# A change to a kernel

A Trainium2 kernel in Tile for eight cores. Each change is traced through the code before it is run; then its result is given, and at the end why.

## The inputs

From the reference program:

~~~python
D_MODEL = 1024
BATCH = 1
SEQ = 1024
DEPTH = 2
HEAD_DIM = 64
GRID_W = 64
NA_HEADS = 4
SW_HEADS = 6
SW_KV_HEADS = 2
AX_HEADS = 6
AX_KV_HEADS = 2
MIX_WIDTH = (NA_HEADS + SW_HEADS + AX_HEADS) * HEAD_DIM
NA_WIN_ROWS = 8
NA_WIN_COLS = 16
SW_RADIUS = 128
BLOCK = 128
T5_BUCKETS = 32
T5_MAX_DIST = 128
ROPE_THETA = 10000.0
FFN_HIDDEN = ((8 * D_MODEL + 3 * 256 - 1) // (3 * 256)) * 256
IN_SPLITS = (NA_HEADS * HEAD_DIM, NA_HEADS * HEAD_DIM, NA_HEADS * HEAD_DIM,
             SW_HEADS * HEAD_DIM, SW_KV_HEADS * HEAD_DIM, SW_KV_HEADS * HEAD_DIM,
             AX_HEADS * HEAD_DIM, AX_KV_HEADS * HEAD_DIM, AX_KV_HEADS * HEAD_DIM)
IN_WIDTH = sum(IN_SPLITS)
GROUP_WIDTHS = (NA_HEADS * HEAD_DIM, SW_HEADS * HEAD_DIM, AX_HEADS * HEAD_DIM)
EPS = 1e-6
NEG_INF = -1e30
kernel_name = "hybrid_parallel_heads_encoder"
_drawn_inputs = setup_float32
def setup_float32(seed: int = 0) -> dict:
    key = jax.random.key(0)
    ks = jax.random.split(key, 18)
    D = D_MODEL
    L = DEPTH
    F = FFN_HIDDEN
    def nrm(k, shape, scale):
        return jax.random.normal(k, shape, jnp.float32) * scale
    return {
        "x": nrm(ks[0], (BATCH, SEQ, D), 1.0),
        "c": nrm(ks[1], (BATCH, D), 1.0),
        "w_mod": nrm(ks[2], (L, D, 6 * D), 0.5 * D ** -0.5),
        "b_mod": nrm(ks[3], (L, 6 * D), 0.01),
        "g_attn": 1.0 + nrm(ks[4], (L, D), 0.01),
        "w_in": nrm(ks[5], (L, D, IN_WIDTH), D ** -0.5),
        "rpb_na": nrm(ks[6], (L, NA_HEADS, 2 * NA_WIN_ROWS - 1, 2 * NA_WIN_COLS - 1), 0.1),
        "sink_sw": nrm(ks[7], (L, SW_HEADS), 0.5),
        "t5_table": nrm(ks[8], (T5_BUCKETS, SW_HEADS), 0.1),
        "gq_ax": 1.0 + nrm(ks[9], (L, HEAD_DIM), 0.01),
        "gk_ax": 1.0 + nrm(ks[10], (L, HEAD_DIM), 0.01),
        "g_group": 1.0 + nrm(ks[11], (L, MIX_WIDTH), 0.01),
        "w_o": nrm(ks[12], (L, MIX_WIDTH, D), MIX_WIDTH ** -0.5),
        "g_ffn": 1.0 + nrm(ks[13], (L, D), 0.01),
        "w_gu": nrm(ks[14], (L, D, 2 * F), D ** -0.5),
        "w_down": nrm(ks[15], (L, F, D), F ** -0.5),
        "g_final": 1.0 + nrm(ks[16], (D,), 0.01),
    }
def setup_float32(seed=0):
    import zlib
    import numpy as np
    out = dict(_drawn_inputs(seed))
    spreads = {}
    factors = {'g_attn': 8.0,
     'rpb_na': 6.647,
     'sink_sw': 8.0,
     't5_table': 7.348,
     'gq_ax': 8.0,
     'gk_ax': 8.0,
     'g_group': 8.0,
     'g_ffn': 8.0,
     'g_final': 5.791}
    for name, (base, spread) in spreads.items():
        noise = np.random.default_rng([zlib.crc32(name.encode()), seed]).standard_normal(out[name].shape)
        drawn = base * np.exp(spread * noise) if base else spread * noise
        out[name] = __import__('jax').numpy.asarray(drawn.astype(out[name].dtype))
    for name, factor in factors.items():
        out[name] = (out[name] * factor).astype(out[name].dtype)
    return out
def setup_inputs():
    return {k: jnp.asarray(v).astype(jnp.bfloat16) for k, v in setup_float32(0).items()}
~~~

## The kernel

This version passes the check below. Parts that the changes do not touch are left out, as marked.

~~~python
import math
import numpy as np
import concourse.bass as bass
from concourse import mybir
from concourse import replica_groups as rg
from concourse.libnrt import PhysicalAddress
from concourse.expressions import smax, smin
F16 = mybir.dt.float16
BF = mybir.dt.bfloat16
F32 = mybir.dt.float32
I32 = mybir.dt.int32
ACT = mybir.ActivationFunctionType
ALU = mybir.AluOpType
AXL = mybir.AxisListType
NEG = -1e30
WINDOW = 1700000
EPS = 1e-6
GROUPS = [list(range(8))]
CORES = ("core_a", "core_b", "hbm")
P = 128
def input_shard_spec():
    return {
        "x": (None, CORES, None),
        "c": (None, CORES),
        "w_mod": (None, CORES, None),
    }
def _t5_onehot():
    rel = np.arange(383, -384, -1)
    n = np.abs(rel)
    nf = np.maximum(n, 8).astype(np.float32)
    large = 8 + (np.log(nf / np.float32(8)) / np.float32(math.log(16.0)) * np.float32(8)).astype(np.int32)
    for edge, val in ((16, 10), (32, 12), (64, 14), (128, 16)):
        large[n == edge] = val
    large = np.minimum(large, 15)
    bucket = (rel > 0) * 16 + np.where(n < 8, n, large)
    oh = np.zeros((33, 768), np.float32)
    for i, r in enumerate(rel):
        oh[bucket[i] if abs(r) <= 128 else 32, i] = 1.0
    return oh
def _na_mask():
    m = np.full((8, P, 10, 64), NEG, np.float32)
    for c in range(8):
        s = min(max(c - 2, 0), 3)
        for q in range(P):
            r, cq = 2 * c + q // 64, q % 64
            rs = min(max(r - 4, 0), 8)
            cs = min(max(cq - 8, 0), 48)
            m[c, q, rs - 2 * s : rs - 2 * s + 8, cs : cs + 16] = 0.0
    return m.reshape(8 * P, 640)
def _rope():
    t = np.arange(1024)
    freqs = (10000.0 ** (-np.arange(0, 32, 2, dtype=np.float32) / 32)).astype(np.float32)
    out = np.zeros((1024, 2, 2, 2, 16), np.float32)
    for a, pos in enumerate((t // 64, t % 64)):
        ang = pos.astype(np.float32)[:, None] * freqs
        out[:, 0, a, 0] = out[:, 0, a, 1] = np.cos(ang)
        out[:, 1, a, 0] = -np.sin(ang)
        out[:, 1, a, 1] = np.sin(ang)
    return out.reshape(1024, 128)
def kernel(tc, ins, outs):
    nc = tc.nc
    import ml_dtypes
    out = outs[0]
    pid = nc.gpsimd.partition_id()
    sel = np.zeros((P, P + 16), np.float32)
    for p in range(P):
        sel[p, p] = 1.0
        sel[p, P + p % 16] = 1.0
    c_id = nc.inline_tensor(sel, name="k_ident")
    c_rope = nc.inline_tensor(_rope(), name="k_rope")
    c_mask = nc.inline_tensor(_na_mask().astype(ml_dtypes.bfloat16), name="k_namask")
    c_oh = nc.inline_tensor(_t5_onehot().astype(ml_dtypes.bfloat16), name="k_t5oh")
    d_sw = nc.dram_tensor("d_sw", [6, 768], BF)
    d_na = nc.dram_tensor("d_na", [8, 1280], BF)
    from contextlib import ExitStack
    with ExitStack() as es:
        cst = es.enter_context(tc.sbuf_pool(name="cst", bufs=1))
        wp = es.enter_context(tc.sbuf_pool(name="wp", bufs=10))
        act = es.enter_context(tc.sbuf_pool(name="act", bufs=1))
        sm = es.enter_context(tc.sbuf_pool(name="sm", bufs=2))
        pp = es.enter_context(tc.sbuf_pool(name="pp", bufs=4))
        pTp = es.enter_context(tc.sbuf_pool(name="pTp", bufs=3))
        s1 = es.enter_context(tc.sbuf_pool(name="s1", bufs=1))
        psS = es.enter_context(tc.psum_pool(name="psS", bufs=2))
        psT = es.enter_context(tc.psum_pool(name="psT", bufs=2))
        psO = es.enter_context(tc.psum_pool(name="psO", bufs=2))
        sync_dep = mybir.DependencyInfo(mybir.DependencyClass.Sync, mybir.DependencyReason.DATA)
        stream = []
        def wdma(out_, in_, after=None):
            n = out_.nbytes()
            if n > 800000:
                h = out_.shape[1] // 2
                wdma(out_[:, 0:h], in_[:, 0:h], after)
                return wdma(out_[:, h:], in_[:, h:], after)
            d = nc.sync.dma_start(out=out_, in_=in_)
            if after is not None:
                tc.add_manual_dep(d.ins, after.ins.name, sync_dep, reason="the send goes first")
            flight = n
            for prev, pn in reversed(stream):
                flight += pn
                if flight > WINDOW:
                    tc.add_manual_dep(d.ins, prev.ins.name, sync_dep, reason="weight window")
# ... lines 103 to 106 left out
        def behind(ins, *prev):
            for p_ in prev:
                tc.add_manual_dep(ins.ins, p_.ins.name, no_sync, reason="issue order")
            return ins
        ccol = cst.tile([P, 1], BF, name="ccol")
        nc.scalar.dma_start(out=ccol[:], in_=ins["c"][:, :].rearrange("o p -> p o"))
        idsel = cst.tile([P, P + 16], F32, name="idsel")
        nc.sync.dma_start(out=idsel[:], in_=c_id[:, :])
        identf = idsel[:, 0:P]
        self_ = idsel[:, P : P + 16]
        warm = cst.tile([P, 512], BF, name="warm")
        nc.vector.memset(warm[:], 0.0)
        def warmup(n, *after, sync=None, tag="S"):
            ps = (psS if tag == "S" else psT).tile([P, 512], F32, name="ps_warm", tag=tag)
            for i in range(n):
                m = nc.tensor.matmul(ps[:], lhsT=warm[:, 0:128], rhs=warm[:], start=True, stop=True)
                behind(m, *after)
                if sync is not None and i == 0:
                    tc.add_manual_dep(m.ins, sync.ins.name, sync_dep, reason="warm up later")
            return m
        wm0 = wp.tile([P, 4096], BF, name="wm0", tag="w")
        wdma(wm0[:, 0:2048], ins["w_mod"][0, :, 0:2048])
        xb = cst.tile([P, 1024], BF, name="xb")
        wdma(xb[:], ins["x"][0, :, :])
        cond = cst.tile([P, 1], F32, name="cond")
        junk0 = cst.tile([P, 1], F32, name="junk0")
        table0 = nc.scalar.activation(junk0[:], warm[:, 0:1], ACT.Silu)
        rows = cst.tile([48, P], BF, name="rows")
        brows = cst.tile([96, P], BF, name="brows")
        row_loads = [nc.scalar.dma_start(out=brows[:], in_=ins["b_mod"][:, :].rearrange("l (k p) -> (l k) p", p=P))]
        for i, nm in enumerate(("g_attn", "g_ffn", "g_group")):
            row_loads.append(
                nc.scalar.dma_start(
                    out=rows[16 * i : 16 * i + 16, :], in_=ins[nm][:, :].rearrange("l (k p) -> (l k) p", p=P)
                )
            )
        behind(row_loads[0], table0)
        silu0 = nc.scalar.activation(cond[:], ccol[:], ACT.Silu)
        cond2 = cst.tile([P, 2], F16, name="cond2")
        nc.vector.tensor_copy(cond2[:, 0:1], cond[:])
        cond_ready = nc.vector.tensor_tensor(cond2[:, 1:2], cond[:], cond2[:, 0:1], op=ALU.subtract)
        setup = wp.tile([P, 4096], BF, name="setup", tag="w")
        oh = setup[0:33, 0:768]
        nc.sync.dma_start(out=oh, in_=c_oh[:, :])
        rp = setup[0:8, 1536:2001]
        nc.sync.dma_start(out=rp, in_=ins["rpb_na"][:, :, :, :].rearrange("l h a c -> (l h) (a c)"))
        rope = cst.tile([P, 2, 64], F32, name="rope")
        nc.gpsimd.dma_start(out=rope[:].rearrange("p a b -> p (a b)"), in_=c_rope[bass.ds(pid * P, P), :])
        gqk = cst.tile([P, 2, 2, 64], BF, name="gqk")
        nc.gpsimd.dma_start(out=gqk[:, 1, :, :], in_=ins["gk_ax"][:, :].partition_broadcast(P))
        t5 = cst.tile([33, 6], BF, name="t5")
        nc.vector.memset(t5[:], NEG)
        behind(nc.scalar.dma_start(out=t5[0:32, :], in_=ins["t5_table"][:, :]), silu0)
        nc.gpsimd.dma_start(out=gqk[:, 0, :, :], in_=ins["gq_ax"][:, :].partition_broadcast(P))
        def load_win(l):
            w = ins["w_in"]
            ch = []
            for spans in (((1152, 1408), (1792, 2048)), ((1408, 1792),), ((256, 768),), ((768, 1152),), ((0, 256),)):
                t = wp.tile([P, 8, sum(b - a for a, b in spans)], BF, name="w_in", tag="w")
                o = 0
                for a, b in spans:
                    wdma(t[:, :, o : o + b - a], w[l, :, a:b].rearrange("(k p) n -> p k n", p=P))
                    o += b - a
                ch.append(t)
            return ch
        def load_wo(l, after):
            ch = []
            for i in range(2):
                t = wp.tile([P, 8, 512], BF, name="w_o", tag="w")
                wdma(t[:], ins["w_o"][l, :, 512 * i : 512 * i + 512].rearrange("(k p) n -> p k n", p=P), after)
                ch.append(t)
            return ch
        def load_gu(l, j):
            t = wp.tile([P, 8, 2, 256], BF, name="w_gu", tag="w")
            for i in range(2):
                wdma(
                    t[:, :, i, :],
                    ins["w_gu"][l, :, 2816 * i + 256 * j : 2816 * i + 256 * j + 256].rearrange("(k p) n -> p k n", p=P),
                )
            return t
        def load_down(l, j):
            n = min(4, 22 - 4 * j)
            t = wp.tile([P, 4, 1024], BF, name="w_dn", tag="w")
            wdma(
                t[:, 0:n, :], ins["w_down"][l, 512 * j : 512 * j + 128 * n, :].rearrange("(k p) n -> p k n", p=P)
            )
            return t
        ident = cst.tile([P, P], F16, name="ident")
        nc.vector.tensor_copy(ident[:], identf)
        identb = cst.tile([P, P], BF, name="identb")
        nc.vector.tensor_copy(identb[:], identf)
        mhalf = cst.tile([P, 8], F32, name="mhalf")
        nc.vector.memset(mhalf[:], -0.5)
        x = act.tile([P, 1024], F32, name="x")
        modcol = cst.tile([P, 96], F32, name="modcol")
        gemvs, evacs, evacs_act = [], [], []
        def gemv(wts, after=None, read_after=()):
            ps = psO.tile([P, 512], F32, name="ps_gemv", tag="O")
            o = 0
            for wt, n in wts:
                for b in range(n):
                    m = nc.tensor.matmul(
                        ps[:, o : o + 2], lhsT=wt[:, 128 * b : 128 * b + 128], rhs=cond2[:], start=True, stop=True
                    )
                    if after is not None and b == 0:
                        behind(m, after)
                    o += 2
            n = o // 2
            part = s1.tile([P, 80], F32, name="part")
            v = ps[:, 0:o].rearrange("p (n two) -> p n two", two=2)
            hi = s1.tile([P, 80], F32, name="part_hi")
            h_ = nc.vector.tensor_copy(hi[:, 0:n], v[:, :, 0])
            if after is not None:
                behind(h_, *(read_after or (evacs[-1],)))
            nc.vector.tensor_tensor(part[:, 0:n], hi[:, 0:n], v[:, :, 1], op=ALU.add)
            return part
        sends, tfs = [], []
        def gather_parts(part, ng):
            send = cst.tile([16, ng, P], F32, name=f"msend{ng}")
            for a in range(0, ng, 4):
                n = min(4, ng - a)
                pt = psT.tile([P, 512], F32, name="ps_tf", tag="T")
# ... lines 229 to 237 left out
            return send, cst.tile([P, ng, P], F32, name=f"mrecv{ng}")
        folds, affs = [], []
        def fold(recv, ng, dst, after=None, summed_after=()):
            ps = psT.tile([P, 512], F32, name="ps_fold", tag="T")
            for g in range(ng):
                folds.append(
                    nc.tensor.matmul(
                        ps[:, 16 * g : 16 * g + 16], lhsT=recv[:, g, :], rhs=self_, start=True, stop=True
                    )
                )
                if after is not None:
                    behind(folds[-1], after)
            end = dst + 16 * ng
            behind(
                nc.vector.tensor_tensor(modcol[:, dst:end], ps[:, 0 : 16 * ng], bcols[:, dst:end], op=ALU.add),
                *summed_after,
            )
        aff = cst.tile([P, 2, 2, 8], F32, name="aff")
        def make_aff(l, f):
            sc = 48 * l + 24 * f + 8
            affs.append(
                nc.vector.scalar_tensor_tensor(
                    out=aff[:, l, f, :],
                    in0=modcol[:, sc : sc + 8],
                    scalar=1.0,
                    in1=gcols[:, 16 * f + 8 * l : 16 * f + 8 * l + 8],
                    op0=ALU.add,
                    op1=ALU.mult,
                )
            )
        warmup(9)
        part = gemv([(wm0, 16)])
        send0, recv0 = gather_parts(part, 1)
        ps = psT.tile([P, 1024], BF, name="ps_t", tag="T")
        tr_a = nc.tensor.transpose(ps[:, 0:48], rows[:], identb[0:48, 0:48])
        gcols = cst.tile([P, 48], F32, name="gcols")
        nc.vector.tensor_copy(gcols[:], ps[:, 0:48])
        ps = psT.tile([P, 1024], BF, name="ps_t", tag="T")
        tr_b = nc.tensor.transpose(ps[:, 0:96], brows[:], identb[0:96, 0:96])
        bcols = cst.tile([P, 96], F32, name="bcols")
        nc.vector.tensor_copy(bcols[:], ps[:, 0:96])
        behind(tr_a, tfs[0])
        behind(tr_b, tfs[0])
        with tc.collective(replica_groups=GROUPS, shared_outs=[recv0[:]], sems=1) as cc:
# ... lines 282 to 284 left out
            cc.wait_inc(cc.sems[0], inc, acquire=[recv0[:]])
        fold(recv0, 1, 0)
        make_aff(0, 0)
        warmup(13, tfs[0], tr_b)
        win0 = load_win(0)
        s_blk = smin(smax(pid - 2, 0), 3)
        w_blk = smin(smax(pid - 1, 0), 5)
        bsw = cst.tile([P, 6, 384], BF, name="bsw")
        mna = cst.tile([P, 640], BF, name="mna")
        bna = cst.tile([64, 2, 4, 704], BF, name="bna")
        def bias_vectors(after):
            swv = setup[0:6, 768:1536]
            for i, n in ((0, 512), (512, 256)):
                ps = psT.tile([P, 512], F32, name="ps_t5", tag="T")
# ... lines 299 to 310 left out
            )
            nc.scalar.dma_start(out=d_na[:, :], in_=rt_)
        def bias_tables(after):
            ld = nc.gpsimd.dma_start(
                out=bsw[:],
                in_=bass.AP(d_sw, 0, [[1, 128], [768, 6], [1, 640]])[
                    :, :, bass.ds((smin(pid, 1) + smax(pid - 6, 0)) * 128, 384)
                ],
            )
            behind(ld, after)
        def na_tables(after):
            ld = nc.gpsimd.dma_start(out=mna[:], in_=c_mask[bass.ds(pid * P, P), :])
            behind(ld, after)
            ld = nc.gpsimd.dma_start(
                out=bna[:].rearrange("p l h k -> p (l h) k"),
                in_=bass.AP(d_na, 1, [[1, 64], [1280, 8], [1, 1216]])[
                    :, :, bass.ds((smin(pid, 2) + smax(pid - 5, 0)) * 128, 704)
                ],
            )
            return behind(ld, after)
        sinkb = cst.tile([P, 2, 6], BF, name="sinkb")
        nsink = cst.tile([P, 2, 6], F32, name="nsink")
        sinkf = cst.tile([P, 2, 6], F32, name="sinkf")
        gfin = cst.tile([P, 1024], BF, name="gfin")
        gfrow = cst.tile([8, P], BF, name="gfrow")
        def sinks(after):
            behind(nc.vector.tensor_scalar(nsink[:], sinkb[:], -1.0, None, op0=ALU.mult), after)
            behind(nc.vector.tensor_copy(sinkf[:], sinkb[:]), after)
        parted = sends[0]
        rt = cst.tile([P, 2, 2, 2, 64], F32, name="rt")
        for i in (1, 0):
            scale = 0.125 if i == 0 else 1.0
            g4 = gqk[:, i, :, :].rearrange("p l (a h c) -> p (l a) h c", a=2, h=2)
            for cs in range(2):
                t4 = rope[:, cs, :].rearrange("p (a h c) -> p a h c", a=2, h=2)
                for l in range(2):
                    o4 = rt[:, l, i, cs, :].rearrange("p (a h c) -> p a h c", a=2, h=2)
                    if cs == 0:
                        behind(
                            nc.vector.scalar_tensor_tensor(
                                out=rt[:, l, i, cs, :], in0=rope[:, cs, :], scalar=scale, in1=gqk[:, i, l, :],
                                op0=ALU.mult, op1=ALU.mult,
                            ),
                            parted,
                        )
                        continue
                    for h in range(2):
                        behind(
                            nc.vector.scalar_tensor_tensor(
# ... lines 360 to 363 left out
                        )
        pows, hts = [], []
        sqh = cst.tile([P, 6, 65], F32, name="sqh")
        nc.vector.memset(sqh[:, :, 64:65], EPS)
        outg = {n: cst.tile([P, n + 1], F32, name=f"outg{n}") for n in (256, 384)}
        for n, o in outg.items():
            nc.vector.memset(o[:, n : n + 1], (EPS * n) ** 0.5)
        def rstd_of(ms, n, tag):
            r = sm.tile([P, 8], F32, name="r" + tag)
            pows.append(nc.gpsimd.tensor_tensor(r[:, 0:n], ms, mhalf[:, 0:n], op=ALU.pow))
            return r
        def row_rstd(src):
            ss = sm.tile([P, 2], F32, name="ssx")
            for i in range(2):
                junk = sm.tile([P, 512], BF, name="junk")
                nc.scalar.activation(junk[:], src[:, 512 * i : 512 * i + 512], ACT.Square, scale=1.0 / 32.0, accum_out=ss[:, i : i + 1])
            t = sm.tile([P, 1], F32, name="sst")
            nc.vector.tensor_scalar(t[:], ss[:, 0:1], ss[:, 1:2], EPS, op0=ALU.add, op1=ALU.add)
            return rstd_of(t[:], 1, "x")
        def modulated(l, f, src):
            r = row_rstd(src)
            hT = s1.tile([P, 8, P], F16, name="hT")
            for i in range(2):
                xr = sm.tile([P, 512], F16, name="xr")
                nc.vector.tensor_scalar(xr[:], src[:, 512 * i : 512 * i + 512], r[:, 0:1], None, op0=ALU.mult)
                pt = psT.tile([P, 4, P], F16, name="ps_h", tag="T")
                for k in range(4):
                    tr(pt[:, k, :], xr[:, 128 * k : 128 * k + 128])
                for k in range(4):
                    a = aff[:, l, f, 4 * i + k : 4 * i + k + 1]
                    b = modcol[:, 48 * l + 24 * f + 4 * i + k : 48 * l + 24 * f + 4 * i + k + 1]
                    if i == 0:
                        nc.scalar.activation(hT[:, 4 * i + k, :], pt[:, k, :], ACT.Identity, bias=b, scale=a)
                    else:
                        hts.append(
                            nc.vector.tensor_scalar(hT[:, 4 * i + k, :], pt[:, k, :], a, b, op0=ALU.mult, op1=ALU.add)
                        )
            return hT
        ORDER = (0, 4, 1, 5, 2, 6, 3, 7)
        def proj(ps, hT, w, after=None):
            for k in ORDER:
                m = nc.tensor.matmul(ps, lhsT=hT[:, k, :], rhs=w[:, k, :], start=(k == 0), stop=(k == 7))
                if after is not None:
                    behind(m, after)
            return m
        def norm_rope(l, i, src, nh, dst, eng=nc.vector, sums_after=(), scale_after=()):
            n = nh * 64
            def heads(t):
                return t.rearrange("p (r g) d -> p r g d", g=2) if len(src.shape) == 4 else t
            nc.scalar.activation(heads(sqh[:, 0:nh, 0:64]), src, ACT.Square, scale=0.125)
            ss = sm.tile([P, 8], F32, name="rss")
# ... lines 415 to 418 left out
            qn = s1.tile([P, 256], F32, name="rqn")
# ... lines 420 to 422 left out
            )
            behind(scaled, *scale_after)
            t1 = s1.tile([P, 256], F32, name="rt1")
            eng.tensor_tensor(
                t1[:, 0:n].rearrange("p (h d) -> p h d", d=64),
                qn[:, 0:n].rearrange("p (h d) -> p h d", d=64),
                rt[:, l, i, 0, :].unsqueeze(1).broadcast_to([P, nh, 64]),
                op=ALU.mult,
            )
            t2 = s1.tile([P, 256], F32, name="rt2")
            t5_ = t2[:, 0:n].rearrange("p (h a s c) -> p h a s c", a=2, s=2, c=16)
            q6 = qn[:, 0:n].rearrange("p (h a s c) -> p h a s c", a=2, s=2, c=16)
            s4 = rt[:, l, i, 1, :].rearrange("p (a s c) -> p a s c", a=2, s=2)
            for s in range(2):
                eng.tensor_tensor(
                    t5_[:, :, :, s, :], q6[:, :, :, 1 - s, :],
                    s4[:, :, s, :].unsqueeze(1).broadcast_to([P, nh, 2, 16]), op=ALU.mult,
                )
            return eng.tensor_tensor(dst, t1[:, 0:n], t2[:, 0:n], op=ALU.add)
        def tr(dst, src):
            return nc.tensor.transpose(dst, src, ident[:])
        gate = cst.tile([P, 4, 1024], F16, name="gate")
        bgate = cst.tile([16, 4, P], BF, name="bgate")
        def second_bias():
            nc.scalar.dma_start(out=gfrow[:], in_=ins["g_final"].rearrange("(j d) -> j d", d=P))
            nc.scalar.dma_start(out=sinkb[:], in_=ins["sink_sw"][:, :].partition_broadcast(P))
            for i in range(4):
                nc.scalar.dma_start(
                    out=bgate[:, i, :],
                    in_=ins["b_mod"][i // 2, 2048 * (1 + i % 2) : 2048 * (2 + i % 2)].rearrange("(j d) -> j d", d=P),
                )
        def second_load(after):
            wma = wp.tile([P, 4096], BF, name="wma", tag="w")
            wdma(wma[:], ins["w_mod"][0, :, 2048:6144])
            return [(wma, 32)]
        def third_load():
            wmb = wp.tile([P, 4096], BF, name="wmb", tag="w")
            wdma(wmb[:], ins["w_mod"][1, :, 0:4096])
            wmc = wp.tile([P, 4096], BF, name="wmc", tag="w")
            wdma(wmc[:, 0:2048], ins["w_mod"][1, :, 4096:6144])
            return [(wmb, 32), (wmc, 16)]
        def exchanged(part, ng):
            msend, mrecv = gather_parts(part, ng)
            with tc.collective(replica_groups=GROUPS, shared_outs=[mrecv[:]], sems=1) as cc:
                inc = cc.remote_dma_broadcast_einops(
                    mrecv[:], msend[:], remote_sem=cc.sems[0], repeat="R j g d -> S (R j) g d"
                )
                cc.wait_inc(cc.sems[0], inc, acquire=[mrecv[:]])
            return mrecv
        def gate_rows(recv, first, i, tag="O"):
            rowsum = cst.tile([16, 2, P], F16, name=f"rowsum{i}")
            ps = (psO if tag == "O" else psT).tile([P, 512], F32, name="ps_rows", tag=tag)
            nc.tensor.matmul(
                ps[0:16, 0:256], lhsT=self_, rhs=recv[:, first : first + 2, :].rearrange("p g d -> p (g d)"),
                start=True, stop=True,
            )
            nc.vector.tensor_tensor(
                rowsum[:].rearrange("p g d -> p (g d)"), ps[0:16, 0:256],
                bgate[:, 2 * i : 2 * i + 2, :].rearrange("p g d -> p (g d)"), op=ALU.add,
            )
            return rowsum
        def spread(dst, rows_, first, idn):
            n = rows_.shape[0]
            for i in range(2):
                pg = psO.tile([P, 512], F32, name="ps_gate", tag="O")
                for j in range(4):
                    r_ = first + 4 * i + j
                    nc.tensor.matmul(
                        pg[:, 128 * j : 128 * j + 128], lhsT=idn[0:n, r_ : r_ + 1].broadcast_to([n, P]),
                        rhs=rows_, start=True, stop=True,
                    )
                nc.scalar.copy(dst[:, 512 * i : 512 * i + 512], pg[:])
        pe_last = []
        def transposed(p, nb, on_act):
            pt = psT.tile([P, 8, P], F16, name="ps_pt", tag="T")
            for b in range(nb):
                last = tr(pt[:, b, :], p[:, 128 * b : 128 * b + 128])
            pe_last.append(last)
            pT = pTp.tile([P, 8, P], F16, name="pT")
            if on_act:
                e = nc.scalar.copy(pT[:, 0:nb, :], pt[:, 0:nb, :])
            else:
                e = nc.vector.tensor_scalar(
                    pT[:, 0:nb, :].bitcast(I32), pt[:, 0:nb, :].bitcast(I32), 0, None, op0=ALU.bitwise_or
                )
                (evacs_act if on_act else evacs).append(e)
            return pT
        yT = act.tile([P, 8, P], F16, name="yT")
        def finish_group(l, O, nh, den, blk0):
            n = nh * 64
            ri = sm.tile([P, 6], F32, name="ri")
            nc.vector.reciprocal(ri[:, 0:nh], den)
            o = outg[n]
            nc.vector.tensor_tensor(
                o[:, 0:n].rearrange("p (h d) -> p h d", d=64),
                O[:, 0:n].rearrange("p (h d) -> p h d", d=64),
                ri[:, 0:nh].unsqueeze(2).broadcast_to([P, nh, 64]),
                op=ALU.mult,
            )
            junk = sm.tile([P, 512], BF, name="junk")
            ss = sm.tile([P, 1], F32, name="ssg")
            nc.scalar.activation(junk[:, 0 : n + 1], o[:], ACT.Square, scale=n**-0.5, accum_out=ss[:])
            r = rstd_of(ss[:], 1, "g")
            y = sm.tile([P, 384], F16, name="yg")
            nc.vector.tensor_scalar(y[:, 0:n], o[:, 0:n], r[:, 0:1], None, op0=ALU.mult)
            return y
        def place_group(l, y, nh, blk0):
            nb = nh // 2
            pt = psT.tile([P, 8, P], F16, name="ps_pt", tag="T")
            for b in range(nb):
                tr(pt[:, b, :], y[:, 128 * b : 128 * b + 128])
            for b in range(nb):
                col = 32 + 8 * l + blk0 + b
                if nh == 6:
                    nc.scalar.mul(yT[:, blk0 + b, :], pt[:, b, :], gcols[:, col : col + 1])
                else:
                    nc.vector.tensor_scalar(
                        yT[:, blk0 + b, :], pt[:, b, :], gcols[:, col : col + 1], None, op0=ALU.mult
                    )
        def residual(ps, g, scale, src):
            tmp = s1.tile([P, 1024], F32, name="tmp", tag="tmp")
            for i in range(2):
                sl = slice(512 * i, 512 * i + 512)
                first = nc.vector.scalar_tensor_tensor(
                    out=tmp[:, sl], in0=ps[i][:], scalar=scale, in1=g[:, sl], op0=ALU.mult, op1=ALU.mult
                )
                if i == 1:
                    behind(first, done)
                done = nc.vector.tensor_tensor(x[:, sl], src[:, sl], tmp[:, sl], op=ALU.add)
            return done
        for l in range(2):
            win = win0 if l == 0 else load_win(1)
            hT = modulated(l, 0, xb if l == 0 else x)
            kv1 = s1.tile([P, 256], F16, name="kv1")
            kv2 = s1.tile([P, 768], F16, name="kv2")
            kt = s1.tile([P, 512], F16, name="kt")
            pA = psS.tile([P, 512], F32, name="ps_s", tag="S")
# ... lines 560 to 562 left out
            pt = psT.tile([P, 8, P], F16, name="ps_pt", tag="T")
            tr(pt[:, 0, :], kt[:, 0:128])
            nc.vector.tensor_copy(kv1[:, 0:128], pt[:, 0, :])
            every = act.tile([P, 8192], F16, name="every", tag="every")
            eax = every[:, 0:2048].rearrange("p (r f) -> p r f", r=8)
            eot = every[:, 2048:8192].rearrange("p (r f) -> p r f", r=8)
            with tc.collective(replica_groups=GROUPS, shared_outs=[every[:]], sems=2) as cc:
                incs = [cc.remote_dma_broadcast_einops(eax, kv1[:], remote_sem=cc.sems[0], repeat="R p f -> S p R f")]
                q = s1.tile([P, 1024], F16, name="q")
                pQ = psO.tile([P, 384], F32, name="ps_o", tag="O")
# ... lines 573 to 577 left out
                pB = psS.tile([P, 512], F32, name="ps_s", tag="S")
# ... lines 579 to 581 left out
                qT0 = s1.tile([P, 1, P], F16, name="qT0")
                pt = psT.tile([P, 8, P], F16, name="ps_pt", tag="T")
# ... lines 584 to 588 left out
                pt = psT.tile([P, 8, P], F16, name="ps_pt", tag="T")
# ... lines 590 to 599 left out
                pD = psO.tile([P, 384], F32, name="ps_o", tag="O")
                proj(pD[:], hT, win[3], last_b)
                pE = psT.tile([P, 256], F32, name="ps_e", tag="T")
# ... lines 603 to 605 left out
                for e_, sem, inc in zip((eax, eot), cc.sems, incs):
                    behind(cc.wait_inc(sem, inc, acquire=[e_]), pows[-1])
            qT1 = s1.tile([P, 2, P], F16, name="qT1")
            qT2 = s1.tile([P, 5, P], F16, name="qT2")
            def rest_of_q(kept):
                rest = norm_rope(
                    l, 0, qax[:, 1:3], 4, q[:, 128:384], nc.gpsimd, sums_after=(roped_q,), scale_after=(qT0_ready,)
                )
                pt = psT.tile([P, 8, P], F16, name="ps_pt", tag="T")
# ... lines 615 to 618 left out
                nc.scalar.mul(qsw, pD[:].rearrange("p (g r d) -> p g r d", g=2, r=3), 0.125)
                nc.scalar.mul(q[:, 768:1024], pE[:], 0.125)
                pt = psT.tile([P, 8, P], F16, name="ps_pt", tag="T")
                for r in range(5):
                    behind(tr(pt[:, r, :], q[:, 384 + 128 * r : 512 + 128 * r]), kept)
                nc.vector.tensor_copy(qT2[:], pt[:, 0:5, :])
                return rest
            def words(dst, src):
                return nc.gpsimd.tensor_copy(dst.bitcast(I32), src.bitcast(I32))
            def windows(after):
                ksw = s1.tile([P, 3, P], F16, name="ksw")
                first = words(ksw[:], eot[:, bass.ds(w_blk, 3), 0:128])
                behind(first, after)
                vsw = s1.tile([P, 3, P], F16, name="vsw")
                words(vsw[:], eot[:, bass.ds(w_blk, 3), 384:512])
                kna = s1.tile([P, 2, 5, P], F16, name="kna")
                for j in range(2):
                    words(
                        kna[:, j, :, :], eot[:, bass.ds(s_blk, 5), 128 + 128 * j : 256 + 128 * j]
                    )
                vna = s1.tile([P, 5, 256], F16, name="vna")
                last = words(vna[:], eot[:, bass.ds(s_blk, 5), 512:768])
                return ksw, vsw, kna, vna, last
            class G:
                pass
            def group(kind, nh, blk0):
                g_ = G()
                g_.kind, g_.nh, g_.blk0 = kind, nh, blk0
                g_.den = sm.tile([P, 6], F32, name="den" + kind)
                g_.nm = sm.tile([P, 6], F32, name="nm" + kind)
                g_.O = None
                return g_
            gax, gsw, gna = group("a", 6, 5), group("s", 6, 2), group("n", 4, 0)
            items = [(gax, 3 * g + r, r, g) for r in range(3) for g in range(2)]
            items += [(gsw, 3 * g + r, r, g) for r in range(3) for g in range(2)]
            items += [(gna, 2 * j + g, j, g) for j in range(2) for g in range(2)]
            def front(it):
                G_, h, r, g = it
                rows_ = slice(64 * g, 64 * g + 64)
                p = pp.tile([P, 1024], F16, name="p")
                nmh, rs = G_.nm[:, h : h + 1], G_.den[:, h : h + 1]
                if G_.kind == "a":
                    S = psS.tile([P, 1024], F32, name="ps_s", tag="S")
                    for i in range(2):
                        m = nc.tensor.matmul(
                            S[:, 512 * i : 512 * i + 512], lhsT=(qT0[rows_, 0, :] if r == 0 else qT1[rows_, r - 1, :]),
                            rhs=eax[rows_, 4 * i : 4 * i + 4, 0:128], start=True, stop=True,
                        )
                    qk.append(m)
# ... lines 668 to 670 left out
                sb = sm.tile([P, 640], F32, name="sb")
                if G_.kind == "s":
                    S = psS.tile([P, 512], F32, name="ps_s", tag="S")
                    n, bias_, lim = 384, bsw[:, h, ::-1], nsink[:, l, h : h + 1]
                    nc.tensor.matmul(S[:, 0:384], lhsT=qT2[rows_, r, :], rhs=ksw[rows_, :, :], start=True, stop=True)
                else:
                    S = psS.tile([P, 1024], F32, name="ps_s", tag="S")
                    n, bias_, lim = 640, mna[:], 3e38
                    for a, b in ((0, 4), (4, 5)):
                        for i in range(2):
                            nc.tensor.matmul(
                                S[64 * i : 64 * i + 64, 128 * a : 128 * b], lhsT=identb[0:64, 0:64],
                                rhs=bna[:, l, h, 64 * i + 640 - 128 * b : 64 * i + 640 - 128 * a][:, ::-1],
                                start=True, stop=False,
# ... lines 685 to 692 left out
            def middle(it, p, on_act):
                return transposed(p, {"a": 8, "s": 3, "n": 5}[it[0].kind], on_act)
            def back(it, pT):
                G_, h, r, g = it
                if G_.O is None:
                    G_.O = psO.tile([P, 512], F32, name="ps_o", tag="O")
                nb = {"a": 8, "s": 3, "n": 5}[G_.kind]
                for b in range(nb):
                    v = {
                        "a": lambda: eax[:, b, 128 + 64 * g : 192 + 64 * g],
                        "s": lambda: vsw[:, b, 64 * g : 64 * g + 64],
                        "n": lambda: vna[:, b, 64 * h : 64 * h + 64],
                    }[G_.kind]()
                    nc.tensor.matmul(
                        G_.O[:, 64 * h : 64 * h + 64], lhsT=pT[:, b, :], rhs=v, start=(b == 0), stop=(b == nb - 1)
                    )
            def finish(G_):
                if G_.kind == "s":
                    es_ = sm.tile([P, 6], F32, name="es")
                    nc.vector.tensor_tensor(es_[:], G_.nm[:], sinkf[:, l, :], op=ALU.add)
                    nc.scalar.activation(es_[:], es_[:], ACT.Exp)
                    nc.vector.tensor_tensor(G_.den[:], G_.den[:], es_[:], op=ALU.add)
                G_.y = finish_group(l, G_.O, G_.nh, G_.den[:, 0 : G_.nh], G_.blk0)
            exps, trs, todo, qk = {}, {}, {}, []
            for n_ in range(len(items) + 3):
                if n_ < len(items):
                    exps[n_] = front(items[n_])
                if n_ == 1:
                    kept = warmup(8, qk[-1], tag="T")
                    rest = rest_of_q(kept)
                    if l == 0:
                        bias_tables(rest)
                        rest = na_tables(rest)
                        wo = load_wo(0, rest)
                        mod_w1 = third_load()
                    ksw, vsw, kna, vna, win_copied = windows(rest)
                if n_ >= 3:
                    G_ = items[n_ - 3][0]
                    back(items[n_ - 3], trs.pop(n_ - 3))
                    if n_ - 2 == len(items) or items[n_ - 2][0] is not G_:
                        finish(G_)
                        todo[n_ + 3] = G_
                if 2 <= n_ < len(items) + 2:
                    it = items[n_ - 2]
                    trs[n_ - 2] = middle(it, exps.pop(n_ - 2), n_ in (3, 5, 9, 11, 13, 15, 17))
                if n_ in todo:
                    G_ = todo.pop(n_)
                    place_group(l, G_.y, G_.nh, G_.blk0)
                if n_ >= 3:
                    G_ = items[n_ - 3][0]
                    for _ in range(4):
                        nc.tensor.matmul(G_.O[:, 384:512], lhsT=warm[:, 0:128], rhs=warm[:, 0:128], start=True, stop=True)
                if l == 0 and n_ == 5:
                    sinks(evacs[-1])
                if l == 0 and n_ == 5:
                    mrecv = exchanged(gemv(mod_w, pe_last[-1]), 2)
                if l == 0 and n_ == 13:
                    rowsum0 = gate_rows(mrecv, 0, 0)
                    spread(gate[:, 0, :], rowsum0[:, 0, :], 0, ident)
            for G_ in todo.values():
                place_group(l, G_.y, G_.nh, G_.blk0)
            po = [psO.tile([P, 512], F32, name="ps_o", tag="O") for _ in range(2)]
            order = [(k, i) for k in (5, 6, 7, 2, 3, 4) for i in range(2)] + [(k, i) for i in range(2) for k in (0, 1)]
            for k, i in order:
                m = nc.tensor.matmul(
                    po[i][:], lhsT=yT[:, k, :], rhs=wo[i][:, k, :], start=(k == 5), stop=(k == 1),
                )
            warmup(5 if l == 0 else 17, m)
            added = residual(po, gate[:, 2 * l, :], 1.0, xb if l == 0 else x)
            if l == 0:
                fold(mrecv, 2, 16, m, (added,))
                make_aff(0, 1)
                part1 = gemv(mod_w1, folds[-1], (affs[-1],))
                warmup(7, folds[-1])
            hT = modulated(l, 1, x)
            if l == 1:
                full = act.tile([P, 8, 1024], BF, name="full", tag="every")
                behind(nc.gpsimd.memset(full[:, 1:8].bitcast(I32), 0), pows[-1])
            hhT = act.tile([P, 22, P], F16, name="hhT")
            for j in range(11):
                w = load_gu(l, j)
                ps = psS.tile([P, 512], F32, name="ps_s", tag="S")
                for k in ORDER:
                    nc.tensor.matmul(
                        ps[:], lhsT=hT[:, k, :], rhs=w[:, k, :, :].rearrange("p a n -> p (a n)"),
                        start=(k == 0), stop=(k == 7),
                    )
                sg = sm.tile([P, 256], F32, name="sg")
                nc.scalar.activation(sg[:], ps[:, 0:256], ACT.Silu)
                hh = sm.tile([P, 256], F16, name="hh")
                nc.vector.scalar_tensor_tensor(
                    out=hh[:], in0=sg[:], scalar=1.0 / 16.0, in1=ps[:, 256:512], op0=ALU.mult, op1=ALU.mult
                )
                pt = psT.tile([P, 8, P], F16, name="ps_pt", tag="T")
                for b in range(2):
                    tr(pt[:, b, :], hh[:, 128 * b : 128 * b + 128])
                nc.vector.tensor_copy(hhT[:, 2 * j : 2 * j + 2, :], pt[:, 0:2, :])
                if l == 0 and j == 1:
                    mrecv1 = exchanged(part1, 3)
                if l == 0 and j == 7:
                    fold(mrecv1, 3, 48)
                    make_aff(1, 0)
                    make_aff(1, 1)
                    rowsum1 = gate_rows(mrecv1, 1, 1, "T")
                    spread(gate[:, 2, :], rowsum1[:, 0, :], 0, ident)
                if l == 0 and j == 9:
                    spread(gate[:, 3, :], rowsum1[:, 1, :], 8, ident)
                if l == 0 and j == 3:
                    spread(gate[:, 1, :], rowsum0[:, 1, :], 8, ident)
                if l == 0 and j == 5:
                    spread(gfin, gfrow[:], 0, identb)
            pd = [psO.tile([P, 512], F32, name="ps_o", tag="O") for _ in range(2)]
            dn, prev = [], None
            for j in range(6):
                w = load_down(l, j)
                dn.append(w)
            order = [(f, i) for f in range(18) for i in range(2)] + [(f, i) for i in range(2) for f in range(18, 22)]
            for f, i in order:
                m = nc.tensor.matmul(
                    pd[i][:], lhsT=hhT[:, f, :], rhs=dn[f // 4][:, f % 4, 512 * i : 512 * i + 512],
                    start=(f == 0), stop=(f == 21),
                )
                if prev is not None:
                    behind(m, prev)
                prev = m if f >= 17 else None
            if l == 0:
                warmup(17, m)
            residual(pd, gate[:, 2 * l + 1, :], 16.0, x)
        r = row_rstd(x)
        yo = s1.tile([P, 1024], BF, name="yo", tag="tmp")
        halves = (slice(0, 512), slice(512, 1024))
        for h in halves:
            nc.vector.scalar_tensor_tensor(
                out=yo[:, h], in0=x[:, h], scalar=r[:, 0:1], in1=gfin[:, h], op0=ALU.mult, op1=ALU.mult
            )
        rows_out = out[0, :, :].rearrange("(r p) f -> p r f", r=8)
        with tc.collective(replica_groups=GROUPS, shared_outs=[full[:]], sems=2) as cc:
            for arm in tc.SwitchCoreId([mybir.EngineType.Pool], n=128):
                rank = arm.logical % 8
                phys = [rg.logical_to_physical_core_id(arm.logical - rank + r, arm.node_id_4) for r in range(8)]
                masks = [rg.get_dma_mask_from_physical(phys[r], phys[0]) for r in range(1, 8)]
                if rank == 0:
                    cc.wait_entry_barrier(synchronizes=[full[:]])
                    for h, sem in zip(halves, cc.sems):
                        cc.wait_inc(sem, sum(bin(m).count("1") for m in masks), acquire=[full[:, 1:8, h]])
                    continue
                dst = PhysicalAddress.from_phys(phys[0])
                for h, sem in zip(halves, cc.sems):
                    cc.remote_dma(
                        full[:, rank, h], yo[:, h], remote_sem=sem, pid=dst.pnc, routing_id=dst.rid,
                        dma_engine_mask=masks[rank - 1],
                    )
# ... lines 845 to 848 left out
~~~

## The check

Each version is built for the chip and then run in the instruction-level simulator with its race detector on. The run must end, and the outputs must be finite and agree with the reference within bounds. A version can fail by a data race, a semaphore race, a deadlock, NaN or inf, wrong values, a read of memory that it has not written, or a refusal by the build. The simulator fills memory that was never written with NaN and refuses most reads of bytes that still belong to an earlier tile. Tile gives a tile its slot at its first write; tiles of one tag take their slots in the order in which the code first writes them, while other ready work may be reordered; a deadlock over slots is found when the kernel is built. The race detector takes semaphore waits and drains, with what follows from them, as order. Queue order serves between TensorE's matmuls and transposes, except in the row-tile case below; on another engine it does not order a compute instruction's write after an earlier compute instruction's read, whatever the distance. It also counts as data races, when nothing orders them, two engines on one PSUM bank and 32-partition quadrant, reads included; two matmuls from different row tiles of one tiling mode into one bank and quadrant; and two Pool instructions in which different Q7 cores both read or both write the same 16 partitions, the cores being counted from each operand's start partition. A wait on an engine's compute instruction covers its earlier compute instructions. Most reads of SBUF or PSUM bytes last written under another tensor's name are refused, padding included.

## Change 1, to the kernel above

~~~diff
--- before.py
+++ after.py
@@ -71,6 +71,7 @@
     c_mask = nc.inline_tensor(_na_mask().astype(ml_dtypes.bfloat16), name="k_namask")
     c_oh = nc.inline_tensor(_t5_onehot().astype(ml_dtypes.bfloat16), name="k_t5oh")
     d_sw = nc.dram_tensor("d_sw", [6, 768], BF)
+    d_gate = nc.dram_tensor("d_gate", [4, 1024], F16)
     d_na = nc.dram_tensor("d_na", [8, 1280], BF)
     from contextlib import ExitStack
     with ExitStack() as es:
@@ -332,7 +333,6 @@
         nsink = cst.tile([P, 2, 6], F32, name="nsink")
         sinkf = cst.tile([P, 2, 6], F32, name="sinkf")
         gfin = cst.tile([P, 1024], BF, name="gfin")
-        gfrow = cst.tile([8, P], BF, name="gfrow")
         def sinks(after):
             behind(nc.vector.tensor_scalar(nsink[:], sinkb[:], -1.0, None, op0=ALU.mult), after)
             behind(nc.vector.tensor_copy(sinkf[:], sinkb[:]), after)
@@ -444,7 +444,6 @@
         gate = cst.tile([P, 4, 1024], F16, name="gate")
         bgate = cst.tile([16, 4, P], BF, name="bgate")
         def second_bias():
-            nc.scalar.dma_start(out=gfrow[:], in_=ins["g_final"].rearrange("(j d) -> j d", d=P))
             nc.scalar.dma_start(out=sinkb[:], in_=ins["sink_sw"][:, :].partition_broadcast(P))
             for i in range(4):
                 nc.scalar.dma_start(
@@ -492,6 +491,21 @@
                         rhs=rows_, start=True, stop=True,
                     )
                 nc.scalar.copy(dst[:, 512 * i : 512 * i + 512], pg[:])
+        def gate_write(rowsum, i, f):
+            r_ = slice(8 * f, 8 * f + 8)
+            return nc.gpsimd.dma_start(out=d_gate[2 * i + f, :].rearrange("(j d) -> j d", d=P), in_=rowsum[r_, f, :])
+        def gate_load(a, b):
+            return nc.gpsimd.dma_start(
+                out=gate[:, a:b, :], in_=bass.AP(d_gate, 1024 * a, [[0, P], [1024, b - a], [1, 1024]])
+            )
+        def late_loads(after):
+            behind(gate_load(2, 4), after)
+            behind(
+                nc.gpsimd.dma_start(
+                    out=gfin[:], in_=ins["g_final"].rearrange("(o d) -> o d", o=1).partition_broadcast(P)
+                ),
+                after,
+            )
         pe_last = []
         def transposed(p, nb, on_act):
             pt = psT.tile([P, 8, P], F16, name="ps_pt", tag="T")
@@ -726,6 +740,8 @@
                         wo = load_wo(0, rest)
                         mod_w1 = third_load()
                     ksw, vsw, kna, vna, win_copied = windows(rest)
+                    if l == 1:
+                        late_loads(win_copied)
                 if n_ >= 3:
                     G_ = items[n_ - 3][0]
                     back(items[n_ - 3], trs.pop(n_ - 3))
@@ -738,7 +754,7 @@
                 if n_ in todo:
                     G_ = todo.pop(n_)
                     place_group(l, G_.y, G_.nh, G_.blk0)
-                if n_ >= 3:
+                if n_ >= 3 and n_ - 2 < len(items) and items[n_ - 2][0] is items[n_ - 3][0]:
                     G_ = items[n_ - 3][0]
                     for _ in range(4):
                         nc.tensor.matmul(G_.O[:, 384:512], lhsT=warm[:, 0:128], rhs=warm[:, 0:128], start=True, stop=True)
@@ -749,6 +765,7 @@
                 if l == 0 and n_ == 13:
                     rowsum0 = gate_rows(mrecv, 0, 0)
                     spread(gate[:, 0, :], rowsum0[:, 0, :], 0, ident)
+                    gate_write(rowsum0, 0, 1)
             for G_ in todo.values():
                 place_group(l, G_.y, G_.nh, G_.blk0)
             po = [psO.tile([P, 512], F32, name="ps_o", tag="O") for _ in range(2)]
@@ -765,6 +782,8 @@
                 part1 = gemv(mod_w1, folds[-1], (affs[-1],))
                 warmup(7, folds[-1])
             hT = modulated(l, 1, x)
+            if l == 0:
+                behind(gate_load(1, 2), pows[-1])
             if l == 1:
                 full = act.tile([P, 8, 1024], BF, name="full", tag="every")
                 behind(nc.gpsimd.memset(full[:, 1:8].bitcast(I32), 0), pows[-1])
@@ -789,18 +808,6 @@
                 nc.vector.tensor_copy(hhT[:, 2 * j : 2 * j + 2, :], pt[:, 0:2, :])
                 if l == 0 and j == 1:
                     mrecv1 = exchanged(part1, 3)
-                if l == 0 and j == 7:
-                    fold(mrecv1, 3, 48)
-                    make_aff(1, 0)
-                    make_aff(1, 1)
-                    rowsum1 = gate_rows(mrecv1, 1, 1, "T")
-                    spread(gate[:, 2, :], rowsum1[:, 0, :], 0, ident)
-                if l == 0 and j == 9:
-                    spread(gate[:, 3, :], rowsum1[:, 1, :], 8, ident)
-                if l == 0 and j == 3:
-                    spread(gate[:, 1, :], rowsum0[:, 1, :], 8, ident)
-                if l == 0 and j == 5:
-                    spread(gfin, gfrow[:], 0, identb)
             pd = [psO.tile([P, 512], F32, name="ps_o", tag="O") for _ in range(2)]
             dn, prev = [], None
             for j in range(6):
@@ -816,8 +823,16 @@
                     behind(m, prev)
                 prev = m if f >= 17 else None
             if l == 0:
-                warmup(17, m)
-            residual(pd, gate[:, 2 * l + 1, :], 16.0, x)
+                warmup(8, m)
+            added = residual(pd, gate[:, 2 * l + 1, :], 16.0, x)
+            if l == 0:
+                fold(mrecv1, 3, 48, m, (added,))
+                make_aff(1, 0)
+                make_aff(1, 1)
+                rowsum1 = gate_rows(mrecv1, 1, 1)
+                warmup(6, folds[-1])
+                gate_write(rowsum1, 1, 0)
+                gate_write(rowsum1, 1, 1)
         r = row_rstd(x)
         yo = s1.tile([P, 1024], BF, name="yo", tag="tmp")
         halves = (slice(0, 512), slice(512, 1024))
~~~

### Trace

1. The diff, hunk by hunk.
   - New DRAM tensor `d_gate` [4, 1024] F16.
   - `gfrow` and its load in `second_bias` go.
   - New helpers: `gate_write` (SBUF `rowsum` to one `d_gate` row), `gate_load` (`d_gate` rows broadcast to `gate[:, a:b, :]`) and `late_loads` (`gate` 2..3 and `gfin`). All are Pool-queue DMAs.
   - `late_loads(win_copied)` in layer 1 at `n_ == 1`.
   - The filler matmuls on `G_.O[:, 384:512]` get a stricter condition.
   - `gate_write(rowsum0, 0, 1)` at `n_ == 13` of layer 0.
   - `gate_load(1, 2)` after layer 0's second `modulated`.
   - The FFN loop loses its fold, affines, gate rows and four spreads.
   - The end of layer 0 gains the fold, two affines, gate rows (tag O), 6 warm-up matmuls (tag S) and two `gate_write`s; `warmup(17, m)` becomes 8.

2. Row indices of the gates. Old `spread(gate[:, 1, :], rowsum0[:, 1, :], 8, ident)` picked rows 8..15 of plane 1, and `spread(gate[:, 2, :], rowsum1[:, 0, :], 0, ident)` rows 0..7 of plane 0. New `gate_write` takes `slice(8 * f, 8 * f + 8)` of plane f: (0,1) sends rows 8..15 to `d_gate[1]`, (1,0) rows 0..7 to `d_gate[2]`, (1,1) rows 8..15 to `d_gate[3]`. Element 128*j+d comes from row j, column d, as in `spread`. Row 0 of `d_gate` is never written; is it read? `gate_load(1, 2)` starts at element 1024 and covers 1024, and `gate_load(2, 4)` starts at 2048 and covers 2048. Row 0 is untouched, and `gate[:, 0, :]` keeps its spread.

3. Operand legality. `rowsum[r_, f, :]` is SBUF [8, 128] F16 and `d_gate[...]` viewed as (j d) is [8, 128] F16, so there is no cast. Starting at partition 8 is a matter for a DMA, not a compute engine. The source `[[0, P], [1024, b - a], [1, 1024]]` has shape [128, b-a, 1024], matching `gate[:, a:b, :]`. It repeats elements only on the source side, which the Trainium skill's DMA page allows ("A source may repeat"). The load of two rows is 128 runs of 4 KiB, a small count.

4. `gfin` load: BF to BF. `gk_ax` [2, 64] broadcast fills [P, 2, 64], so `partition_broadcast` appears to prepend a dimension. For `"(o d) -> o d", o=1` that would give [P, 1, 1024] against `gfin[:]` [P, 1024]. Would the builder refuse it? Element counts and order agree, and the extra dimension has size 1. No printed line shows how the DMA builder treats a unit dimension, so this stays a residual risk rather than a finding.

5. Who orders the DRAM traffic? `gate_write` and `gate_load` both name the tensor `d_gate`, one through a slice and the other through a built pattern. The Trainium skill's DMA page says one queue does not order two DMAs, so a completion wait is needed. Tile traces accesses by tensor and emits the semaphore for read after write. The `behind` edges add only issue order. Rows 2..3 are written at the end of layer 0 and read in layer 1, so program order is write then read. Row 1 is written at `n_ == 13` and loaded after `hT = modulated(l, 1, x)`, also in that order.

6. Are `gate` and `gfin` written before their first reads? `gate[:, 1, :]` is read by layer 0's closing `residual(pd, gate[:, 2 * l + 1, :], ...)`, after `gate_load(1, 2)`. `gate[:, 2, :]` is read by layer 1's first residual and `gate[:, 3, :]` by its second, both after `late_loads` at `n_ == 1`. `gfin` is first read in the final `yo` multiply. Each read follows its DMA in the code, so Tile waits on the DMA.

7. The moved fold. `fold(mrecv1, 3, 48, m, (added,))` writes `modcol[:, 48:96]`. First readers: `make_aff(1, 0)` and `make_aff(1, 1)` right after (columns 56..63 and 80..87), then layer 1's `modulated`. All follow. `mrecv1` comes from the exchange at `j == 1`, whose `wait_inc` acquires it, and it has its own `cst` tile. `added` is now assigned from this residual; `residual` returns `done`, an instruction, so `behind` accepts it.

8. PSUM slots, tag O, two of them. Layer 0 after attention: `po` (2), the `ps_gemv` of `part1`, then, the FFN spreads being gone, `pd` (2), then `ps_rows` of `gate_rows(mrecv1, 1, 1)`. `ps_rows` needs the slot of a tile that residual has read. Could this lock? The residual's inputs are `pd`, `gate[:, 1, :]` and `x`, none dependent on `ps_rows`. Layer 1's `pQ` comes next, after the vector add has read `ps_rows`. Tag T gets one `ps_fold`, read by the vector add held behind `added`, which waits on earlier matmuls, vector work, ScalarE's earlier reads of `x` and the load. No cycle.

9. Tag S: `warmup(8, m)` takes one slot and `warmup(6, folds[-1])` the next. The matmuls are start/stop groups that nothing reads. `folds[-1]` is a TensorE instruction earlier in code. The Trainium skill's PSUM page warns that a start clears bits over a whole bank; each of these tiles has its own bank, so no open accumulation is hit.

10. Filler condition. `items` has 16 entries and `n_` runs 0..18. At `n_ = 3`, items[1] and items[0] are both `gax`: runs. At `n_ = 8`, items[6] is `gsw` and items[5] `gax`: skipped, just after `finish`. At `n_ = 18`, 16 < 16 is false and the index is never evaluated. Columns 384..511 of O are unread by `O[:, 0:n]` with n at most 384, so fewer writes remove nothing needed.

11. Pool queue. `gate_write(rowsum0, 0, 1)` waits on a vector add. `gate_load(1, 2)` sits behind `pows[-1]`, a Pool instruction of the preceding `modulated`. `late_loads` sits behind the last `words` copy of layer 1, whose inputs do not depend on these loads. Does a Pool wait feed back? `gate_load(1, 2)` waits on the earlier `gate_write`, which depends on `mrecv` of `n_ == 5` only; `gate_load(2, 4)` waits on writes from layer 0's end. All edges run forward in code.

12. SBUF shrinks by `gfrow`'s 256 bytes per partition; all other tiles exist already. No printed line still names `gfrow`. Lines of `gather_parts`, `front` and `rest_of_q` are left out, but nothing here turns on them.

13. Weighing: no certain fault. The riskiest new access is `gate_load` reading `d_gate` through a broadcast pattern; it is closed by both accesses naming `d_gate` in program order, so that Tile's traced dependency becomes a completion wait. The remaining doubt is the unit dimension in the `gfin` load, a possible build refusal. The forecast is a pass.

Verdict before the run: it passes the check (chance of passing: 80 in 100).

### Result

The version passed the check.

## Why change 1 passed

A near version produced NaN or inf:

~~~text
concourse.bass_interp.WorkerFailure: Worker process crashed during simulation: 1 (exit code 1), 2 (exit code 1), 3 (exit code 1), 4 (exit code 1), 5 (exit code 1), 6 (exit code 1), 7 (exit code 1), 8 (exit code 1)
Worker 1 raised bass_rust.NonfiniteError: d_gate has 131072 nan elements, 100%
(The other workers' errors are in this exception's `raised`, and on stderr.)
~~~

From that version to this one:

~~~diff
--- before.py
+++ after.py
@@ -655,5 +655,5 @@
                 return ksw, vsw, kna, vna, last
             class G:
-                behind(gate_load(1, 2), pows[-1])
+                pass
             def group(kind, nh, blk0):
                 g_ = G()
@@ -783,4 +783,6 @@
                 warmup(7, folds[-1])
             hT = modulated(l, 1, x)
+            if l == 0:
+                behind(gate_load(1, 2), pows[-1])
             if l == 1:
                 full = act.tile([P, 8, 1024], BF, name="full", tag="every")
~~~

The place that could most easily break is row 1 of `d_gate`: DRAM that no input fills, written by one Pool DMA and read back by another. The write is `gate_write(rowsum0, 0, 1)`, traced in layer 0 at `n_ == 13`. The read is `behind(gate_load(1, 2), pows[-1])`, placed under `if l == 0` after `hT = modulated(l, 1, x)`, so it is traced later. The deciding rule, from the code and the way Tile traces accesses, is that a read waits only for writes traced before it. Here Tile can make the load wait for the write's completion; Pool queue order would not be enough, since the Trainium skill's DMA page says a queue does not order two dependent DMAs.

In the near version that load stood in the body of `class G:`, which runs when the definition is reached, before the item loop. In layer 0 no `gate_write` had been traced by then, so the load had nothing to wait for. The message fits: `d_gate has 131072 nan elements, 100%` is 128 partitions × 1024 elements of the broadcast row, all unwritten. `pows[-1]` orders only against a Pool power instruction and could not help.

Rows 2 and 3 are written at the end of layer 0 and loaded by `late_loads` in layer 1. Row 0 is never loaded.

On a chip. No chip run of this version is shown, and a pass in the simulator leaves that open.

The trace in hindsight. The forecast was right. Step 5 decided it: write of row 1 at `n_ == 13`, load after the second `modulated`, both under the name `d_gate`; step 2 closed the unwritten row 0. The near run confirms that this code order matters. Step 11 is false in "depends on `mrecv` of `n_ == 5` only": `gate_rows` also reads `bgate`, loaded by `second_bias`, and takes a psO slot; these too are traced earlier, so no cycle follows. Step 8 overstates one wait: with two psO slots, layer 1's `pQ` can take the slot that the other `pd` tile leaves, so it need not follow the add that reads `ps_rows`; this makes no cycle either. The pass settles step 4's open doubt: the builder accepts the `gfin` broadcast as written. Step 5's wait rested on Tile tracing a hand-built pattern over `d_gate`, which the clean run supports.

To carry over. When a value is passed through a DRAM scratch tensor, check for each row that the load is traced after the write that fills it, counting loop trips, and remember that a class body runs where it stands.
